# A change to a kernel

A Trainium2 kernel in Tile. Each change is traced through the code before it is run; then its result is given, and at the end why.

## The inputs

From the reference program:

~~~python
D_MODEL = 2048
BATCH = 1
SEQ = 256
DEPTH = 1
DEC_BATCH = 8
DEC_SEQ = 8
PAST_LEN = 2048
PAGE_SIZE = 128
D_MIX = D_MODEL
D_A = D_MIX // 2
A_HEADS = 8
A_EXPAND = 128
A_VDIM = D_A // A_HEADS
FORGET_DIM = A_HEADS * A_EXPAND
C_CONV = D_MIX - D_A
CONV_W = 31
CHUNK = 64
D_FF = 5632
MEM_LEN = 256
XA_HEADS = 4
XA_HDIM = 128
XA_DIM = XA_HEADS * XA_HDIM
D_IN = 2 * FORGET_DIM + 2 * D_A + 2 * C_CONV
EPS = 1e-6
FFN_RES = 0.5
kernel_name = 'hymba_hgrn2_conformer_macaron_step'
_drawn_inputs = setup_inputs
def setup_inputs(seed: int = 0) -> dict:
    key = jax.random.key(seed)
    ks = iter(jax.random.split(key, 48))
    def nrm(shape, scale):
        return scale * jax.random.normal(next(ks), shape, jnp.float32)
    def gain(shape):
        return 1.0 + nrm(shape, 0.05)
    return {
        'x_prompt': nrm((BATCH, SEQ, D_MODEL), 1.0),
        'x_sample': nrm((DEC_BATCH, DEC_SEQ, D_MODEL), 1.0),
        'mem_prompt': nrm((BATCH, MEM_LEN, D_MODEL), 1.0),
        'state_hgrn': nrm((DEPTH, DEC_BATCH, A_HEADS, A_EXPAND, A_VDIM), 0.1),
        'state_conv': nrm((DEPTH, DEC_BATCH, CONV_W - 1, C_CONV), 0.5),
        'cache_mem_k': nrm((DEPTH, DEC_BATCH, MEM_LEN, XA_HEADS, XA_HDIM), 1.0),
        'cache_mem_v': nrm((DEPTH, DEC_BATCH, MEM_LEN, XA_HEADS, XA_HDIM), 1.0),
        'norm_ffn1': gain((DEPTH, D_MODEL)),
        'ffn1_w_gate': nrm((DEPTH, D_MODEL, D_FF), D_MODEL ** -0.5),
        'ffn1_w_up': nrm((DEPTH, D_MODEL, D_FF), D_MODEL ** -0.5),
        'ffn1_w_down': nrm((DEPTH, D_FF, D_MODEL), D_FF ** -0.5),
        'norm_mix': gain((DEPTH, D_MODEL)),
        'w_in': nrm((DEPTH, D_MODEL, D_IN), D_MODEL ** -0.5),
        'hgrn_lb': nrm((DEPTH + 1, FORGET_DIM), 0.5),
        'hgrn_gnorm': gain((DEPTH, A_VDIM)),
        'conv_w': nrm((DEPTH, CONV_W, C_CONV), CONV_W ** -0.5),
        'conv_b': nrm((DEPTH, C_CONV), 0.02),
        'conv_ln_g': gain((DEPTH, C_CONV)),
        'conv_ln_b': nrm((DEPTH, C_CONV), 0.02),
        'w_out': nrm((DEPTH, D_MIX, D_MODEL), D_MIX ** -0.5),
        'norm_xattn': gain((DEPTH, D_MODEL)),
        'norm_mem': gain((DEPTH, D_MODEL)),
        'xattn_wq': nrm((DEPTH, D_MODEL, XA_DIM), D_MODEL ** -0.5),
        'xattn_wk': nrm((DEPTH, D_MODEL, XA_DIM), D_MODEL ** -0.5),
        'xattn_wv': nrm((DEPTH, D_MODEL, XA_DIM), D_MODEL ** -0.5),
        'xattn_wo': nrm((DEPTH, XA_DIM, D_MODEL), XA_DIM ** -0.5),
        'norm_ffn2': gain((DEPTH, D_MODEL)),
        'ffn2_w_gate': nrm((DEPTH, D_MODEL, D_FF), D_MODEL ** -0.5),
        'ffn2_w_up': nrm((DEPTH, D_MODEL, D_FF), D_MODEL ** -0.5),
        'ffn2_w_down': nrm((DEPTH, D_FF, D_MODEL), D_FF ** -0.5),
        'norm_final': gain((D_MODEL,)),
    }
def setup_inputs(seed=0):
    import zlib
    import numpy as np
    out = dict(_drawn_inputs(seed))
    spreads = {}
    factors = {'hgrn_gnorm': 3.158,
     'conv_b': 3.677,
     'conv_ln_b': 7.799,
     'norm_xattn': 8.0,
     'norm_ffn2': 3.359}
    for name, (base, spread) in spreads.items():
        noise = np.random.default_rng([zlib.crc32(name.encode()), seed]).standard_normal(out[name].shape)
        drawn = base * np.exp(spread * noise) if base else spread * noise
        out[name] = __import__('jax').numpy.asarray(drawn.astype(out[name].dtype))
    for name, factor in factors.items():
        out[name] = (out[name] * factor).astype(out[name].dtype)
    return out
~~~

## The kernel

This version passes the check below.

~~~python
import contextlib
import dataclasses
import numpy as np
import concourse.bacc as bacc
import concourse.bass as bass
import concourse.tile as tile
from concourse import bass_utils, mybir
F32 = mybir.dt.float32
F32R = mybir.dt.float32r
U8 = mybir.dt.uint8
AF = mybir.ActivationFunctionType
ALU = mybir.AluOpType
AX = mybir.AxisListType
P = 128
DM = 2048
KT = DM // P
FF = 5632
FT = FF // P
NP = 256
NS = 64
T = NP + NS
NSEQ = 8
TS = 8
NH = 8
NC = 8
TAPS = 31
PAD = TAPS - 1
USEQ = PAD + TS
UW = PAD + NP + NSEQ * USEQ
XH = 4
MEM = 256
XCUTS = ((0, 1), (1, 2), (2, 4), (4, 6), (6, 8), (8, 12), (12, 16))
HEAD = 5
EPS = 1e-6
PARTS = [8, 8, 8, 8, 8, 4]
LEVELS = [(0, T), (1, T), (2, T), (4, T), (8, NP), (16, NP), (32, NP)]
V_NORM = {"ffn1": 0, "mix": 16, "xattn": 32, "mem": 48, "ffn2": 64, "final": 80}
V_LB = 96
V_GN = 112
V_CB = 113
V_LG = 121
V_LBIAS = 129
V_CW = 137
V_TOT = V_CW + TAPS * NC
G_TOT = 2 * 3 * FT + 8 + 48 + 16 + 4 + 4
CRATE = 1.65
def mixer_order():
    convs = [("c", i) for i in range(NC)]
    heads = [("h", i) for i in range(NH)]
    return convs[:1] + [p for pair in zip(convs[1:], heads) for p in pair] + heads[-1:]
def restride(ap, offset, dims):
    base = ap.ap
    return dataclasses.replace(ap, offset=ap.offset + offset, ap=[list(base[0])] + [list(d) for d in dims])
def hymba(tc, A, O):
    nc = tc.nc
    count = [0]
    def tl(pool, shape, dt, tag, bufs):
        count[0] += 1
        return pool.tile(shape, dt, tag=tag, name=f"{tag}_{count[0]}", bufs=bufs)
    def after(ins, first):
        tc.add_manual_dep(
            ins.ins,
            first.ins.name,
            mybir.DependencyInfo(mybir.DependencyClass.NoSync, mybir.DependencyReason.DATA),
            reason="accumulation",
        )
    with (
        tc.tile_pool(name="const", bufs=1) as cp,
        tc.tile_pool(name="main", bufs=1) as mp,
        tc.tile_pool(name="psum", bufs=1, space=bass.MemoryType.PSUM) as pp,
    ):
        def phase(name):
            return tc.tile_pool(name=name, bufs=1, reuse_waits="tile")
        def acc():
            return tl(pp, [P, 512], F32, "acc", 4)
        def sm():
            return tl(pp, [P, 512], F32, "sm", 4)
        vec = cp.tile([P, V_TOT], F32, name="vec")
        x0 = cp.tile([P, KT + T], F32, name="x0")
        xparts = [x0[:, KT:].unsqueeze(1)]
        for k0, k1 in XCUTS[1:]:
            xparts.append(cp.tile([P, k1 - k0, T], F32, name=f"x{k0}"))
        xs = [xp[:, k - k0, :] for (k0, k1), xp in zip(XCUTS, xparts) for k in range(k0, k1)]
        ones = cp.tile([P, P], F32, name="ones")
        ident = cp.tile([P, P], F32, name="ident")
        eps = cp.tile([P, 1], F32, name="eps")
        msk = cp.tile([P, len(LEVELS), T], U8, name="msk")
        vmask = cp.tile([P, NSEQ], F32, name="vmask")
        sel = cp.tile([P, NS], F32, name="sel")
        at = [cp.tile([P, T], F32, name=f"at{i}") for i in range(2)]
        lb = cp.tile([P, NH], F32, name="lb")
        oml = cp.tile([P, NH], F32, name="oml")
        noml = cp.tile([P, NH], F32, name="noml")
        kT = cp.tile([P, XH, MEM], F32, name="kT")
        vM = cp.tile([P, 2, 512], F32, name="vM")
        rmem = cp.tile([P, MEM], F32, name="rmem")
        def norm(name, k):
            c = V_NORM[name] + k
            return vec[:, c : c + 1]
        def split(hi, lo, src):
            nc.scalar.copy(hi, src)
            nc.vector.tensor_tensor(lo, src, hi.bitcast(F32), ALU.subtract)
        def pair(tag, w=T):
            return (tl(mp, [P, w], F32R, tag + "h", 16), tl(mp, [P, w], F32R, tag + "l", 17 if tag == "h" else 16))
        fetched = [0]
        units = []
        upos = [0]
        ahead = [4]
        def load(cuts=(0, 1024)):
            raw = tl(mp, [P, 1024], F32, "raw", 3)
            g, u = divmod(fetched[0], 2)
            for a, b in zip(cuts, cuts[1:]):
                nc.sync.dma_start(raw[:, a:b], A["w"][g, :, u * 1024 + a : u * 1024 + b])
            fetched[0] += 1
            return raw
        def halves():
            units.append((tl(mp, [P, 1024], F32R, "whi", 4), tl(mp, [P, 1024], F32R, "wlo", 4)))
            return units[-1]
        early = []
        def fetch():
            with tc.high_priority():
                raw = early.pop(0) if early else load()
                split(*halves(), raw)
        def unit():
            while len(units) < 2 * G_TOT and len(units) < upos[0] + ahead[0]:
                fetch()
            u = units[upos[0]]
            units[upos[0]] = None
            upos[0] += 1
            return u
        queues = []
        def pump():
            for q in queues:
                q["due"] = q.get("due", 0) + q["rate"]
                while q["due"] >= 1:
                    q["due"] -= 1
                    while q["jobs"]:
                        try:
                            next(q["jobs"][0])
                            break
                        except StopIteration:
                            q["jobs"].pop(0)
        def drain():
            while any(q["jobs"] for q in queues):
                pump()
            queues.clear()
        mms = [0]
        pace = [4]
        def tick(n):
            mms[0] += n
            if mms[0] >= pace[0]:
                mms[0] -= pace[0]
                pump()
        def mm3(out, w, kk, xh, xl, first, last):
            hi = w[0][:, kk * P : (kk + 1) * P]
            lo = w[1][:, kk * P : (kk + 1) * P]
            nc.tensor.matmul(out, hi, xh, start=first, stop=False)
            nc.tensor.matmul(out, hi, xl, start=False, stop=False)
            nc.tensor.matmul(out, lo, xh, start=False, stop=last)
            tick(1)
        def strip(xg, ps, between=None):
            for half in range(2):
                if half and between is not None:
                    between()
                w = unit()
                for kk in range(8):
                    k = half * 8 + kk
                    mm3(ps, w, kk, *xg[k], k == 0, k == KT - 1)
        def root(r, ps, n):
            v = tl(mp, [P, r.shape[-1]], F32, "sq", 2)
            a = sm()[:, : r.shape[-1]]
            nc.scalar.activation(r, ps, AF.Sqrt, bias=eps, scale=1.0 / n)
            nc.scalar.activation(v, ps, AF.Identity, bias=eps, scale=1.0 / n)
            nc.vector.reciprocal(r, r)
            nc.scalar.activation(a, r, AF.Square)
            nc.vector.scalar_tensor_tensor(a, v, -0.5, a, ALU.mult, ALU.mult)
            nc.vector.scalar_tensor_tensor(r, a, 1.5, r, ALU.add, ALU.mult)
        class Stat:
            def __init__(self, tail=False):
                self.n = 0
                self.tail = tail
            def add(self, x):
                if self.n == 0:
                    self.total = tl(mp, [P, T], F32, "ssq", 1)
                    nc.scalar.activation(self.total, x, AF.Square)
                else:
                    s = tl(mp, [P, T], F32, "sq", 2)
                    nc.scalar.activation(s, x, AF.Square)
                    if self.n < KT - 1 or not self.tail:
                        nc.gpsimd.tensor_tensor(self.total, self.total, s, ALU.add)
                    else:
                        self.last = s
                self.n += 1
            def rstd(self):
                ps = sm()
                nc.tensor.matmul(ps[:, :T], ones, self.total, start=True, stop=not self.tail)
                if self.tail:
                    nc.tensor.matmul(ps[:, :T], ones, self.last, start=False, stop=True)
                r = tl(mp, [P, T], F32, "r", 1)
                root(r, ps[:, :T], DM)
                return r
        def scaled_split(k, name, gain=None):
            h, l = pair("xg")
            gain = norm(name, k) if gain is None else gain
            nc.scalar.activation(h, xs[k], AF.Copy, scale=gain)
            nc.vector.scalar_tensor_tensor(l, xs[k], gain, h.bitcast(F32), ALU.mult, ALU.subtract)
            return h, l
        def ffn(pool, xg, root_of, done, setup=None, head=None, close=None):
            def gate(pg, r):
                t = tl(pool, [P, T], F32, "fa", 2)
                nc.vector.tensor_tensor(t, pg[:, :T], r, ALU.mult)
                nc.scalar.activation(t, t, AF.Silu)
                nc.vector.tensor_tensor(t, t, r, ALU.mult)
                return t
            def up(pu, t):
                hp = pair("h")
                h = tl(pool, [P, T], F32, "fb", 2)
                nc.vector.tensor_tensor(h, pu[:, :T], t, ALU.mult)
                split(*hp, h)
                return hp
            for pi, np_ in enumerate(PARTS):
                last_part = pi == len(PARTS) - 1
                hs = []
                if pi == 0 and head is not None:
                    r, strips_ = head(xg)
                    for pg, pu in strips_:
                        t = gate(pg, r)
                        if pu is None:
                            pu = acc()
                            strip(xg, pu[:, :T])
                        hs.append(up(pu, t))
                while len(hs) < np_:
                    if last_part and close is not None:
                        close(len(hs))
                    pg = acc()
                    strip(xg, pg[:, :T])
                    if pi == 0 and not hs:
                        r = root_of()
                    t = gate(pg, r)
                    pu = acc()
                    strip(xg, pu[:, :T])
                    hs.append(up(pu, t))
                w = None
                if last_part and close is not None:
                    close(np_)
                for n in range(KT):
                    if n * np_ % 8 == 0:
                        w = unit()
                    ps = acc()
                    for kk in range(np_):
                        mm3(ps[:, :T], w, n * np_ % 8 + kk, *hs[kk], kk == 0, kk == np_ - 1)
                    nc.vector.scalar_tensor_tensor(xs[n], ps[:, :T], 0.5, xs[n], ALU.mult, ALU.add)
                    if last_part:
                        done(n)
                if pi == 0 and setup is not None:
                    setup(pool)
        def first_strips(xg):
            with tc.manual_schedule():
                nc.gpsimd.memset(ones, 1.0)
                nc.gpsimd.memset(eps, EPS)
                warm = sm()
                for _ in range(8):
                    nc.tensor.matmul(warm[:, :P], ones, ones, start=True, stop=True)
                table = cp.tile([P, 1], F32, name="table")
                nc.scalar.copy(table, eps)
                nc.sync.dma_start(x0, A["x"][:, : KT + T])
                def load_x(i, queue):
                    k0, k1 = XCUTS[i]
                    queue.dma_start(xparts[i].rearrange("p a b -> p (a b)"), A["x"][:, KT + k0 * T : KT + k1 * T])
                load_x(1, nc.scalar)
                nblocks = KT * HEAD
                raws = [load((0, 256, 1024)), load()]
                load_x(2, nc.sync)
                raws.append(load())
                parts = list(range(3, len(XCUTS)))
                sq = []
                def x_tile(k):
                    if k:
                        xg.append(scaled_split(k, "ffn1", x0[:, k : k + 1]))
                    else:
                        h, l = pair("xg")
                        gain = x0[:, :1]
                        nc.vector.tensor_scalar(h, xs[0], gain, None, ALU.mult)
                        nc.vector.scalar_tensor_tensor(l, xs[0], gain, h.bitcast(F32), ALU.mult, ALU.subtract)
                        xg.append((h, l))
                def square(k):
                    if k == 0:
                        sq.append(tl(mp, [P, T], F32, "ssq", 1))
                        nc.scalar.activation(sq[0], xs[0], AF.Square)
                    else:
                        q = tl(mp, [P, T], F32, "sq", 2)
                        nc.scalar.activation(q, xs[k], AF.Square)
                        nc.vector.tensor_tensor(sq[0], sq[0], q, ALU.add)
                def cast(u, a, b):
                    if a == 0:
                        halves()
                    hi, lo = units[u]
                    split(hi[:, a:b], lo[:, a:b], raws[u][:, a:b])
                    if b == 1024:
                        if fetched[0] < nblocks // 8 + 4:
                            raws.append(load())
                        if parts:
                            load_x(parts.pop(0), nc.sync)
                        if len(raws) == 8:
                            nc.sync.dma_start(vec, A["vec"])
                work = []
                for k in range(KT):
                    work.append((k * HEAD, 0, x_tile, (k,)))
                    if k > 2:
                        work.append((k * HEAD + 2, 2, square, (k - 3,)))
                work += [(nblocks - 8 + 2 * k, 2, square, (KT - 3 + k,)) for k in range(3)]
                for u in range(nblocks // 8 + 2):
                    step = 256 if u == 0 else 512 if u == 1 else 1024
                    for a in range(0, 1024, step):
                        work.append((u * 8 + a // P, 1, cast, (u, a, a + step)))
                work.sort(key=lambda z: z[:2])
                ps = [sm() for _ in range(2)] + [acc() for _ in range(HEAD - 2)]
                for i in range(nblocks):
                    while work and work[0][0] <= i + 8:
                        _, _, f, args = work.pop(0)
                        f(*args)
                    if i % 8 == 0:
                        w = units[upos[0]]
                        units[upos[0]] = None
                        upos[0] += 1
                    k = i // HEAD
                    mm3(ps[i % HEAD][:, :T], w, i % 8, *xg[k], k == 0, k == KT - 1)
                while work:
                    _, _, f, args = work.pop(0)
                    f(*args)
                early.extend(raws[len(units) :])
                tot = sm()
                nc.tensor.matmul(tot[:, :T], ones, sq[0], start=True, stop=True)
                r = tl(mp, [P, T], F32, "r", 1)
                root(r, tot[:, :T], DM)
            tc.no_sync_barrier()
            ps.append(None)
            return r, list(zip(ps[::2], ps[1::2]))
        mems = []
        def setup(fp):
            nc.sync.dma_start(ident, A["ident"])
            nc.sync.dma_start(vmask, A["vmask"])
            nc.sync.dma_start(sel, A["sel"])
            for i0 in range(0, len(LEVELS), 3):
                i1 = min(i0 + 3, len(LEVELS))
                t = tl(fp, [P, 3, T], F32, "t4k", 2)
                nc.sync.dma_start(t[:, : i1 - i0], A["msk"][:, i0:i1, :])
                nc.vector.tensor_copy(msk[:, i0:i1, :], t[:, : i1 - i0])
            nc.gpsimd.memset(at[0], 0.0)
            nc.gpsimd.memset(at[1], 0.0)
            l0 = vec[:, V_LB : V_LB + NH]
            l1 = vec[:, V_LB + NH : V_LB + 2 * NH]
            lmax = cp.tile([P, NH], F32, name="lmax")
            le0 = cp.tile([P, NH], F32, name="le0")
            le1 = cp.tile([P, NH], F32, name="le1")
            nc.vector.tensor_tensor(lmax, l0, l1, ALU.max)
            nc.vector.tensor_tensor(le0, l0, lmax, ALU.subtract)
            nc.vector.tensor_tensor(le1, l1, lmax, ALU.subtract)
            nc.scalar.activation(le0, le0, AF.Exp)
            nc.scalar.activation(le1, le1, AF.Exp)
            nc.vector.tensor_tensor(le1, le0, le1, ALU.add)
            nc.vector.reciprocal(le1, le1)
            nc.vector.tensor_tensor(lb, le0, le1, ALU.mult)
            nc.vector.tensor_scalar(oml, lb, -1.0, 1.0, ALU.mult, ALU.add)
            nc.vector.tensor_scalar(noml, lb, 1.0, None, ALU.subtract)
            mtot = tl(fp, [P, 1024], F32, "mtot", 1)
            for g in range(4):
                m = fp.tile([P, 4, MEM], F32, name=f"mem{g}")
                mems.append(m)
                flat = m.rearrange("p a b -> p (a b)")
                nc.sync.dma_start(flat, A["mem"][:, g, :])
                if g == 0:
                    nc.scalar.activation(mtot, flat, AF.Square)
                else:
                    s = tl(fp, [P, 1024], F32, "t4k", 2)
                    nc.scalar.activation(s, flat, AF.Square)
                    nc.gpsimd.tensor_tensor(mtot, mtot, s, ALU.add)
            nc.gpsimd.tensor_tensor(mtot[:, :512], mtot[:, :512], mtot[:, 512:], ALU.add)
            nc.gpsimd.tensor_tensor(mtot[:, :MEM], mtot[:, :MEM], mtot[:, MEM:512], ALU.add)
            ps = sm()
            nc.tensor.matmul(ps[:, :MEM], ones, mtot[:, :MEM], start=True, stop=True)
            root(rmem, ps[:, :MEM], DM)
        with phase("ffn1") as fp:
            stat1 = Stat(True)
            mpairs = []
            def mem_tiles(n):
                for k in range(len(mpairs), n):
                    mx = mems[k // 4][:, k % 4, :]
                    nc.vector.scalar_tensor_tensor(mx, mx, norm("mem", k), rmem, ALU.mult, ALU.mult)
                    mpairs.append(pair("h", MEM))
                    split(*mpairs[k], mx)
            order = contextlib.ExitStack()
            def close(n):
                if n == PARTS[-1]:
                    order.enter_context(tc.manual_schedule(engines={mybir.EngineType.PE}))
                else:
                    mem_tiles(3 * n)
            ffn(fp, [], None, lambda n: stat1.add(xs[n]), setup, first_strips, close)
            mem_tiles(KT)
            pv = [acc() for _ in range(4)]
            xg = []
            for k in range(KT):
                mh, ml = mpairs[k]
                w = unit()
                for mt in range(2):
                    a = slice(mt * P, (mt + 1) * P)
                    for i in range(2):
                        b = slice(i * 512, i * 512 + 512)
                        ps = pv[2 * i + mt]
                        nc.tensor.matmul(ps, mh[:, a], w[0][:, b], start=k == 0, stop=False)
                        nc.tensor.matmul(ps, mh[:, a], w[1][:, b], start=False, stop=False)
                        nc.tensor.matmul(ps, ml[:, a], w[0][:, b], start=False, stop=k == KT - 1)
                if k == 2:
                    r = stat1.rstd()
                    for n in range(KT):
                        t = tl(fp, [P, T], F32, "gt", 2)
                        nc.vector.scalar_tensor_tensor(t, xs[n], norm("mix", n), r, ALU.mult, ALU.mult)
                        hp = pair("xg")
                        split(*hp, t)
                        xg.append(hp)
            for mt in range(2):
                nc.scalar.copy(vM[:, mt, :], pv[mt])
            nc.sync.dma_start(O["mv"], vM)
            kM = tl(fp, [P, 2, 512], F32, "t4k", 2)
            for mt in range(2):
                nc.scalar.copy(kM[:, mt, :], pv[2 + mt])
            nc.sync.dma_start(O["mk"], kM)
            order.close()
        with phase("mixer") as wk:
            def tmp(tag, bufs=2, w=T):
                return tl(wk, [P, w], F32, tag, bufs)
            qpad = wk.tile([P, NSEQ, 32], F32, name="qpad")
            nc.gpsimd.memset(qpad, 0.0)
            dws = [None] * NC
            csum = []
            oc = [None] * KT
            def keys():
                for h in range(XH):
                    ps = sm()
                    for mt in range(2):
                        s = slice(mt * P, (mt + 1) * P)
                        nc.tensor.transpose(ps[:, s], kM[:, mt, h * P : (h + 1) * P], ident)
                    nc.scalar.copy(kT[:, h, :], ps[:, :MEM])
            def conv_in(c):
                u = tl(wk, [P, UW], F32, "u", 3)
                nc.gpsimd.memset(u[:, :PAD], 0.0)
                nc.sync.dma_start(u[:, PAD + NP :], A["conv"][c])
                pa, pb = acc(), acc()
                strip(xg, pa[:, :T])
                if c == 0:
                    keys()
                strip(xg, pb[:, :T])
                us = u[:, PAD + NP :].rearrange("p (s j) -> p s j", j=USEQ)
                sg = tmp("sg", 1)
                nc.scalar.activation(sg, pb[:, :T], AF.Sigmoid)
                nc.vector.tensor_tensor(u[:, PAD : PAD + NP], pa[:, :NP], sg[:, :NP], ALU.mult)
                nc.vector.tensor_tensor(
                    us[:, :, PAD:],
                    pa[:, NP:T].rearrange("p (s j) -> p s j", j=TS),
                    sg[:, NP:].rearrange("p (s j) -> p s j", j=TS),
                    ALU.mult,
                )
                nc.sync.dma_start(O["conv"][c], u[:, NP:])
                return u, us
            def conv_taps(c, u, us):
                dw = tl(mp, [P, T], F32, "hl", 17)
                ds = dw[:, NP:].rearrange("p (s j) -> p s j", j=TS)
                cb = vec[:, V_CB + c : V_CB + c + 1]
                c0 = V_CW + c * TAPS
                wide = restride(vec[:, c0 : c0 + TAPS], 0, [[0, 2], [0, TS], [1, TAPS]])
                for j in range(TAPS):
                    cw = vec[:, c0 + j : c0 + j + 1]
                    if j == 0:
                        nc.vector.tensor_scalar(dw[:, :NP], u[:, :NP], cw, cb, ALU.mult, ALU.add)
                    else:
                        nc.vector.scalar_tensor_tensor(dw[:, :NP], u[:, j : j + NP], cw, dw[:, :NP], ALU.mult, ALU.add)
                    if j % 8 == 7 or j == TAPS - 1:
                        g = j // 8
                        pr = tl(wk, [P, 2, TS, TAPS], F32, "taps", 1)
                        win = restride(us[:, 2 * g : 2 * g + 2, :], 0, [[USEQ, 2], [1, TS], [1, TAPS]])
                        nc.vector.tensor_tensor(pr, win, wide, ALU.mult)
                        yield
                        nc.vector.tensor_reduce(ds[:, 2 * g : 2 * g + 2, :], pr, AX.X, ALU.add)
                    yield
                nc.scalar.activation(dw[:, NP:], dw[:, NP:], AF.Identity, bias=cb)
                dws[c] = dw
                if c == 0:
                    csum.append(tmp("csum", 1))
                    nc.scalar.copy(csum[0], dw)
                else:
                    nc.vector.tensor_tensor(csum[0], csum[0], dw, ALU.add)
            def conv_norm():
                ps = sm()
                nc.tensor.matmul(ps[:, :T], ones, csum[0], start=True, stop=True)
                mu = tmp("mu", 1)
                nc.scalar.mul(mu, ps[:, :T], 1.0 / (NC * P))
                vs = tmp("csum", 1)
                yield
                for c in range(NC):
                    nc.vector.tensor_tensor(dws[c], dws[c], mu, ALU.subtract)
                    if c == 0:
                        nc.scalar.activation(vs, dws[c], AF.Square)
                    else:
                        s = tl(mp, [P, T], F32, "sq", 2)
                        nc.scalar.activation(s, dws[c], AF.Square)
                        nc.vector.tensor_tensor(vs, vs, s, ALU.add)
                    yield
                ps = sm()
                nc.tensor.matmul(ps[:, :T], ones, vs, start=True, stop=True)
                rs = tmp("mu", 1)
                root(rs, ps[:, :T], NC * P)
                yield
                for c in range(NC):
                    nc.vector.tensor_tensor(dws[c], dws[c], rs, ALU.mult)
                    nc.scalar.activation(
                        dws[c],
                        dws[c],
                        AF.Silu,
                        bias=vec[:, V_LBIAS + c : V_LBIAS + c + 1],
                        scale=vec[:, V_LG + c : V_LG + c + 1],
                    )
                    oc[NH + c] = pair("h")
                    split(*oc[NH + c], dws[c])
                    yield
            def head_in(h):
                s0 = tl(wk, [P, NSEQ, P], F32, "t4", 4)
                nc.sync.dma_start(s0, A["s0"][h])
                pf = acc()
                strip(xg, pf[:, :T])
                f = tmp("f")
                nc.scalar.activation(f, pf[:, :T], AF.Sigmoid)
                qk = tl(wk, [P, 2 * T], F32, "qk", 2)
                q, k = qk[:, :T], qk[:, T:]
                nc.scalar.activation(k, f, AF.Identity, bias=oml[:, h : h + 1], scale=noml[:, h : h + 1])
                nc.scalar.activation(f, f, AF.Identity, bias=lb[:, h : h + 1], scale=oml[:, h : h + 1])
                pq = acc()
                strip(xg, pq[:, :T])
                nc.scalar.activation(q, pq[:, :T], AF.Silu)
                late = {}
                hq["jobs"].append(head(h, s0, f, qk, late))
                pi = acc()
                strip(xg, pi[:, :T])
                vT = tmp("vT")
                nc.scalar.copy(vT, pi[:, :T])
                late["v"] = vT
                pg = acc()
                strip(xg, pg[:, :T])
                gt = tmp("gt")
                nc.scalar.activation(gt, pg[:, :T], AF.Silu)
                late["g"] = gt
            def to_tokens(src, tag, bufs):
                ps = sm()
                for b, t0 in enumerate((0, P, T - P)):
                    nc.tensor.transpose(ps[:, b * P : (b + 1) * P], src[:, t0 : t0 + P], ident)
                out = tl(wk, [P, 3, P], F32, tag, bufs)
                nc.scalar.copy(out.rearrange("p a b -> p (a b)"), ps[:, : 3 * P])
                return out
            def head(h, s0, f, qk, late):
                q, k = qk[:, :T], qk[:, T:]
                a = at[h % 2]
                fall = tmp("fall", 2)
                fp = f
                foff = 0
                yield
                yield
                for i, (H, w) in enumerate(LEVELS):
                    g = sm()
                    for b in range(2):
                        s = slice(b * P, (b + 1) * P)
                        nc.tensor.matmul(g[:, s], k[:, s], q[:, s], start=True, stop=True)
                    if w == T:
                        nc.tensor.matmul(g[:, NP:T], k[:, T - P :], q[:, NP:], start=True, stop=True)
                    if H == 0:
                        nc.vector.tensor_tensor(q, q, f, ALU.mult)
                    else:
                        nb = w // (2 * H)
                        dst = restride(qk, H, [[T - H, 2], [2 * H, nb], [1, H]])
                        mul = restride(fp, 0, [[1, 2], [2, nb], [0, H]])
                        nc.vector.tensor_tensor(dst, dst, mul, ALU.mult)
                        nf = fall[:, foff : foff + nb]
                        nc.vector.tensor_tensor(nf, restride(fp, 0, [[2, nb]]), restride(fp, 1, [[2, nb]]), ALU.mult)
                        if H == 4:
                            f8 = foff + NP // 8
                        fp = nf
                        foff += nb
                    if H == 0:
                        nc.vector.copy_predicated(a, msk[:, i, :], g[:, :T])
                    else:
                        nc.vector.copy_predicated(
                            *(restride(z, H, [[2 * H, nb], [1, H]]) for z in (a, msk[:, i, :], g))
                        )
                    yield
                    if h < NH - 1:
                        yield
                f64 = foff - NP // 64
                nc.scalar.copy(
                    restride(qpad.rearrange("p a b -> p (a b)"), 0, [[64, 4], [40, 2], [1, TS]]),
                    restride(q, NP, [[2 * TS, 4], [TS, 2], [1, TS]]),
                )
                ket = to_tokens(k, "ket", 2)
                yield
                vt = to_tokens(late["v"], "vt", 2)
                up = slice(64, P)
                vm = tl(wk, [P, NSEQ, P], F32, "t4", 4)
                for i in range(NSEQ):
                    nc.scalar.activation(vm[up, i, :], vt[up, 2, :], AF.Copy, scale=vmask[up, i : i + 1])
                yield
                px = sm()
                for i2 in range(2):
                    for c in range(4):
                        i = 2 * c + i2
                        rows = slice(32 * c, 32 * c + 32)
                        nc.tensor.matmul(
                            px[rows, :P],
                            qpad[:, i, :],
                            s0[:, i, :],
                            start=i2 == 0,
                            stop=i2 == 1,
                            tile_position=(0, 32 * c),
                        )
                xi = tl(wk, [P, P], F32, "xi", 1)
                nc.scalar.copy(xi, px[:, :P])
                yield
                po = sm()
                first = nc.tensor.matmul(po[:, :P], vt[:, 0, :], a[:, :P], start=True, stop=False, skip_group_check=True)
                def more(*args):
                    after(nc.tensor.matmul(*args, start=False, stop=True, skip_group_check=True), first)
                more(po[:, P:NP], vt[:, 1, :], a[:, P:NP])
                more(po[:, NP:T], vt[:, 2, :], a[:, NP:])
                more(po[:, NP:T], xi, sel)
                yield
                for i in range(NSEQ):
                    nc.scalar.activation(s0[:, i, :], s0[:, i, :], AF.Copy, scale=fall[:, f8 + i : f8 + i + 1])
                pu = [sm(), sm()]
                st = tl(wk, [P, 4, P], F32, "st", 1)
                for c in range(4):
                    rows = slice((c % 2) * 64, (c % 2) * 64 + 64)
                    cs = slice(c // 2 * P, (c // 2 + 1) * P)
                    nc.tensor.matmul(pu[c % 2][:, cs], ket[rows, c // 2, :], vt[rows, c // 2, :], start=True, stop=True)
                yield
                for c in range(4):
                    cs = slice(c // 2 * P, (c // 2 + 1) * P)
                    if c == 0:
                        nc.vector.tensor_copy(st[:, 0, :], pu[0][:, cs])
                    else:
                        nc.vector.scalar_tensor_tensor(
                            st[:, c, :], st[:, c - 1, :], fall[:, f64 + c : f64 + c + 1], pu[c % 2][:, cs], ALU.mult, ALU.add
                        )
                nc.sync.dma_start(O["sp"][h], st[:, 3, :])
                yield
                for c in range(3):
                    s = slice((c + 1) * 64, (c + 2) * 64)
                    more(po[:, s], st[:, c, :], q[:, s])
                yield
                o2 = tmp("vT")
                nc.scalar.activation(o2, po[:, :T], AF.Square)
                yield
                for b in range(2):
                    rows = slice(64 + 32 * b, 96 + 32 * b)
                    ps = sm()
                    nc.tensor.matmul(
                        ps,
                        ket[rows, 2, :],
                        vm[rows, 4 * b : 4 * b + 4, :].rearrange("p a b -> p (a b)"),
                        start=True,
                        stop=True,
                        tile_position=(64 + 32 * b, 0),
                    )
                    so = s0[:, 4 * b : 4 * b + 4, :].rearrange("p a b -> p (a b)")
                    nc.vector.tensor_tensor(so, so, ps, ALU.add)
                nc.sync.dma_start(O["ss"][h], s0)
                ps = sm()
                nc.tensor.matmul(ps[:, :T], ones, o2, start=True, stop=True)
                root(o2, ps[:, :T], P)
                yield
                nc.vector.tensor_tensor(o2, po[:, :T], o2, ALU.mult)
                nc.vector.scalar_tensor_tensor(o2, o2, vec[:, V_GN : V_GN + 1], late["g"], ALU.mult, ALU.mult)
                oc[h] = pair("h")
                split(*oc[h], o2)
            hq = {"rate": 1, "jobs": []}
            cq = {"rate": CRATE, "jobs": []}
            queues.extend([hq, cq])
            for kind, i in mixer_order():
                if kind == "c":
                    cq["jobs"].append(conv_taps(i, *conv_in(i)))
                    if i == NC - 1:
                        cq["jobs"].append(conv_norm())
                else:
                    head_in(i)
            while cq["jobs"]:
                pump()
            stat = Stat(True)
            xg = []
            for part in range(2):
                if part:
                    drain()
                for n in range(KT):
                    ps = acc()
                    w = unit()
                    for kk in range(8):
                        mm3(ps[:, :T], w, kk, *oc[(1 - part) * NH + kk], kk == 0, kk == 7)
                    nc.vector.tensor_tensor(xs[n], ps[:, :T], xs[n], ALU.add)
                    if part:
                        xg.append(scaled_split(n, "xattn"))
                        stat.add(xs[n])
        with phase("xattn") as ap:
            scale = float(128.0**-0.5)
            roots = []
            qs = []
            qms = []
            os_ = []
            pm = ap.tile([P, 1024], F32, name="pm")
            nc.gpsimd.memset(pm, 0.0)
            for h in range(XH):
                qm = ap.tile([P, NSEQ, 32], F32, name=f"qm{h}")
                nc.gpsimd.memset(qm, 0.0)
                qms.append(qm)
            kv = {}
            def load_kv(name, j):
                for g in range(4):
                    t = tl(ap, [P, 1024], F32, "kv", 8)
                    nc.sync.dma_start(t, A[name][j, g])
                    kv[name, j, g] = t
            def exps(ps, out, n, sums):
                mx = tl(ap, [P, n], F32, f"mx{n}", 2)
                nc.vector.tensor_reduce(mx, ps, AX.X, ALU.max)
                nc.vector.tensor_scalar(mx, mx, -scale, None, ALU.mult)
                for j in range(n):
                    nc.scalar.activation(
                        out[:, j, :], ps[:, j, :], AF.Exp, bias=mx[:, j : j + 1], scale=scale, accum_out=sums[:, j : j + 1]
                    )
                nc.vector.reciprocal(sums, sums)
            def qstrip(h):
                ps = acc()
                strip(xg, ps[:, :T], (lambda: roots.append(stat.rstd())) if h == 0 else None)
                q = tl(ap, [P, T], F32, "q", XH)
                nc.vector.tensor_tensor(q, ps[:, :T], roots[0], ALU.mult)
                nc.gpsimd.tensor_copy(
                    restride(qms[h].rearrange("p a b -> p (a b)"), 0, [[128, 2], [40, 4], [1, TS]]),
                    restride(q, NP, [[32, 2], [TS, 4], [1, TS]]),
                )
                qs.append(q)
                os_.append(pair("h"))
            def attend(h):
                for _ in range(5 if h == 0 else 2):
                    yield
                ps = sm()
                for j in range(2):
                    nc.tensor.matmul(
                        ps[:, j * 256 : (j + 1) * 256], qs[h][:, j * P : (j + 1) * P], kT[:, h, :], start=True, stop=True
                    )
                pr = tl(ap, [P, 2, MEM], F32, "pr", 2)
                sums = tl(ap, [P, 2], F32, "sums", 2)
                exps(ps.rearrange("p (a b) -> p a b", a=2), pr, 2, sums)
                for j in range(2):
                    nc.vector.tensor_scalar(pr[:, j, :], pr[:, j, :], sums[:, j : j + 1], None, ALU.mult)
                yield
                yield
                pt = sm()
                for mc in range(2):
                    for j in range(2):
                        nc.tensor.transpose(
                            pt[:, mc * 256 + j * P : mc * 256 + (j + 1) * P], pr[:, j, mc * P : (mc + 1) * P], ident
                        )
                pT = tl(ap, [P, 2, NP], F32, "pT", 2)
                nc.scalar.copy(pT.rearrange("p a b -> p (a b)"), pt)
                yield
                po = sm()
                for mc in range(2):
                    nc.tensor.matmul(
                        po[:, :NP], vM[:, mc, h * P : (h + 1) * P], pT[:, mc, :], start=mc == 0, stop=mc == 1
                    )
                split(os_[h][0][:, :NP], os_[h][1][:, :NP], po[:, :NP])
            def attend_sample(j):
                yield
                yield
                ps = sm()
                for i4 in range(4):
                    for c in range(4):
                        h, i = 2 * j + c // 2, (c % 2) * 4 + i4
                        nc.tensor.matmul(
                            ps[c * 32 : (c + 1) * 32, :MEM],
                            qms[h][:, i, :],
                            kv["ck", j, i // 2][:, ((i % 2) * 2 + c // 2) * MEM : ((i % 2) * 2 + c // 2 + 1) * MEM],
                            start=i4 == 0,
                            stop=i4 == 3,
                            tile_position=(0, c * 32),
                        )
                pr = tl(ap, [P, 1, MEM], F32, "prs", 2)
                sums = tl(ap, [P, 1], F32, "sums1", 2)
                exps(ps[:, :MEM].unsqueeze(1), pr, 1, sums)
                yield
                yield
                pt = sm()
                for mc in range(2):
                    nc.tensor.transpose(pt[:, mc * P : (mc + 1) * P], pr[:, 0, mc * P : (mc + 1) * P], ident)
                nc.vector.tensor_copy(
                    restride(pm, 0, [[P, 8], [40, 4], [1, TS]]), pt[:, :256].rearrange("p (a b c) -> p a b c", a=8, b=4)
                )
                yield
                po = sm()
                for mc in range(2):
                    for i4 in range(4):
                        for c in range(4):
                            i = (c % 2) * 4 + i4
                            b = mc * 512 + c * 128 + i4 * 32
                            v0 = (i % 2) * 512 + mc * 256 + (c // 2) * P
                            nc.tensor.matmul(
                                po[c * 32 : (c + 1) * 32, :P],
                                pm[:, b : b + 32],
                                kv["cv", j, i // 2][:, v0 : v0 + P],
                                start=mc == 0 and i4 == 0,
                                stop=mc == 1 and i4 == 3,
                                tile_position=(0, c * 32),
                            )
                on = tl(ap, [P, P], F32, "on", 1)
                nc.vector.tensor_scalar(on, po[:, :P], sums, None, ALU.mult)
                yield
                pt = sm()
                nc.tensor.transpose(pt[:, :P], on, ident)
                for c in range(2):
                    h = 2 * j + c
                    split(os_[h][0][:, NP:], os_[h][1][:, NP:], pt[:, c * 64 : (c + 1) * 64])
            aq = {"rate": 1, "jobs": []}
            sq = {"rate": 1, "jobs": []}
            queues.extend([aq, sq])
            pace[0] = 2
            load_kv("ck", 0)
            load_kv("cv", 0)
            load_kv("ck", 1)
            load_kv("cv", 1)
            for h in range(XH):
                qstrip(h)
                aq["jobs"].append(attend(h))
                if h % 2:
                    sq["jobs"].append(attend_sample(h // 2))
            drain()
            stat = Stat()
            xg = []
            for n in range(KT):
                if n % 2 == 0:
                    w = unit()
                ps = acc()
                for kk in range(XH):
                    mm3(ps[:, :T], w, n % 2 * 4 + kk, *os_[kk], kk == 0, kk == XH - 1)
                nc.vector.tensor_tensor(xs[n], ps[:, :T], xs[n], ALU.add)
                xg.append(scaled_split(n, "ffn2"))
                stat.add(xs[n])
        with phase("ffn2") as fp:
            prev, stat1 = stat, Stat(True)
            def last(n):
                stat1.add(xs[n])
                nc.scalar.activation(xs[n], xs[n], AF.Copy, scale=norm("final", n))
                if n == 1:
                    warm = cp.tile([P, 1], F32, name="warm")
                    nc.scalar.activation(warm, stat1.total[:, :1], AF.Sqrt)
            ffn(fp, xg, prev.rstd, last)
            r = stat1.rstd()
            for (k0, k1), y in zip(XCUTS, xparts):
                nc.vector.tensor_tensor(y, y, r.unsqueeze(1).to_broadcast([P, k1 - k0, T]), ALU.mult)
                nc.sync.dma_start(O["y"][:, k0:k1, :], y)
def strips(w):
    k, n = w.shape
    a = w.reshape(k // P, P, n // P, P).transpose(2, 1, 0, 3)
    return a.reshape(n // P, P, k)
def downs(w):
    out = []
    f0 = 0
    for np_ in PARTS:
        a = w[f0 * P : (f0 + np_) * P].reshape(np_, P, KT, P).transpose(2, 1, 0, 3)
        g = 16 // np_
        a = a.reshape(KT // g, g, P, np_ * P).transpose(0, 2, 1, 3)
        out.append(a.reshape(KT // g, P, 2048))
        f0 += np_
    return out
def ffn_groups(w_gate, w_up, w_down, head=0):
    g, u, d = strips(w_gate), strips(w_up), downs(w_down)
    out = []
    both = [w[j] for j in range(FT) for w in (g, u)]
    if head:
        a = np.stack(both[:head], axis=1)
        a = a.reshape(P, head, KT, P).transpose(0, 2, 1, 3).reshape(P, -1, 2048)
        out.append(a.transpose(1, 0, 2))
    f0 = 0
    for pi, np_ in enumerate(PARTS):
        out += [w[None] for w in both[max(2 * f0, head) : 2 * (f0 + np_)]]
        out.append(d[pi])
        f0 += np_
    return out
def pack(i):
    f = {k: np.asarray(v) for k, v in i.items()}
    groups = ffn_groups(f["ffn1_w_gate"][0], f["ffn1_w_up"][0], f["ffn1_w_down"][0], HEAD)
    kv = np.concatenate([f["xattn_wv"][0], f["xattn_wk"][0]], axis=1)
    groups.append(kv.reshape(8, 2, P, 1024).transpose(0, 2, 1, 3).reshape(8, P, 2048))
    win = strips(f["w_in"][0])
    for kind, j in mixer_order():
        cols = (32 + j, 40 + j) if kind == "c" else (8 + j, j, 16 + j, 24 + j)
        groups += [win[c : c + 1] for c in cols]
    wout = strips(f["w_out"][0])
    for half in (wout[:, :, 1024:], wout[:, :, :1024]):
        groups.append(half.reshape(8, 2, P, 1024).transpose(0, 2, 1, 3).reshape(8, P, 2048))
    groups.append(strips(f["xattn_wq"][0]))
    wo = strips(f["xattn_wo"][0])
    groups.append(wo.reshape(4, 4, P, 512).transpose(0, 2, 1, 3).reshape(4, P, 2048))
    groups += ffn_groups(f["ffn2_w_gate"][0], f["ffn2_w_up"][0], f["ffn2_w_down"][0])
    w = np.concatenate(groups, axis=0)
    x = np.concatenate([f["x_prompt"][0], f["x_sample"].reshape(NS, DM)], axis=0)
    x = x.T.reshape(KT, P, T).transpose(1, 0, 2).reshape(P, KT * T)
    x = np.concatenate([f["norm_ffn1"].reshape(KT, P).T, x], axis=1)
    mem = np.ascontiguousarray(f["mem_prompt"][0].T.reshape(KT, P, MEM).transpose(1, 0, 2)).reshape(P, 4, 1024)
    def cols(v):
        return v.reshape(-1, P).T
    vec = np.concatenate(
        [cols(f[n]) for n in ("norm_ffn1", "norm_mix", "norm_xattn", "norm_mem", "norm_ffn2", "norm_final")]
        + [cols(f[n]) for n in ("hgrn_lb", "hgrn_gnorm", "conv_b", "conv_ln_g", "conv_ln_b")]
        + [f["conv_w"][0].reshape(TAPS, NC, P).transpose(2, 1, 0).reshape(P, NC * TAPS)],
        axis=1,
    )
    s0 = np.ascontiguousarray(f["state_hgrn"][0].transpose(1, 2, 0, 3))
    buf = np.zeros((NC, P, NSEQ, USEQ), np.float32)
    buf[:, :, :, :PAD] = f["state_conv"][0].reshape(NSEQ, PAD, NC, P).transpose(2, 3, 0, 1)
    ck = f["cache_mem_k"][0].reshape(4, 2, MEM, 2, 2, P).transpose(3, 0, 5, 1, 4, 2)
    cv = f["cache_mem_v"][0].reshape(4, 2, 2, P, 2, 2, P).transpose(4, 0, 3, 1, 2, 5, 6)
    msk = np.zeros((P, len(LEVELS), T), np.float32)
    rows = np.arange(P)[:, None]
    for t0 in (0, P, NP):
        n = min(P, T - t0)
        base = t0 if t0 < NP else T - P
        s = base + rows
        t = t0 + np.arange(n)[None, :]
        for j, (H, wd) in enumerate(LEVELS):
            if t0 >= wd:
                continue
            if H == 0:
                m = s == t
            else:
                m = (s // (2 * H) == t // (2 * H)) & (s % (2 * H) < H) & (t % (2 * H) >= H)
            msk[:, j, t0 : t0 + n] = m
    vmask = np.zeros((P, NSEQ), np.float32)
    for j in range(NSEQ):
        vmask[64 + j * TS : 64 + (j + 1) * TS, j] = 1.0
    sel = np.zeros((P, NS), np.float32)
    for j in range(NS):
        sel[j // 16 * 32 + j % 16, j] = 1.0
    return {
        "w": w,
        "x": x,
        "mem": mem,
        "vec": np.ascontiguousarray(vec),
        "s0": s0,
        "conv": buf.reshape(NC, P, NSEQ * USEQ),
        "ck": np.ascontiguousarray(ck).reshape(2, 4, P, 1024),
        "cv": np.ascontiguousarray(cv).reshape(2, 4, P, 1024),
        "ident": np.eye(P, dtype=np.float32),
        "msk": msk,
        "vmask": vmask,
        "sel": sel,
    }
OUTS = {
    "y": (P, KT, T),
    "sp": (NH, P, P),
    "ss": (NH, P, NSEQ, P),
    "conv": (NC, P, PAD + NSEQ * USEQ),
    "mk": (P, 2, XH * P),
    "mv": (P, 2, XH * P),
}
def kernel(**inputs):
    arrays = {"in_" + k: v for k, v in pack(inputs).items()}
    nc = bacc.Bacc("TRN2", target_bir_lowering=False, num_devices=1, dynamic_dma_scratch_size=1024)
    A = {
        k[3:]: nc.dram_tensor(k, v.shape, mybir.dt.from_np(v.dtype), kind="ExternalInput").ap()
        for k, v in arrays.items()
    }
    O = {k: nc.dram_tensor("out_" + k, s, F32, kind="ExternalOutput").ap() for k, s in OUTS.items()}
    with tile.TileContext(nc) as tc:
        hymba(tc, A, O)
    res = bass_utils.run_bass_kernel_spmd(nc, [arrays], core_ids=[0]).results[0]
    got = {k: np.asarray(res["out_" + k]) for k in OUTS}
    y = got["y"].transpose(2, 1, 0).reshape(T, DM)
    conv = got["conv"]
    cs = conv[:, :, PAD:].reshape(NC, P, NSEQ, USEQ)[:, :, :, TS:]
    return (
        np.ascontiguousarray(y[:NP]).reshape(1, NP, DM),
        np.ascontiguousarray(y[NP:]).reshape(NSEQ, TS, DM),
        got["sp"].reshape(1, 1, NH, P, P),
        np.ascontiguousarray(conv[:, :, :PAD].transpose(2, 0, 1)).reshape(1, 1, PAD, NC * P),
        np.ascontiguousarray(got["mk"].transpose(1, 0, 2)).reshape(1, 1, MEM, XH, P),
        np.ascontiguousarray(got["mv"].transpose(1, 0, 2)).reshape(1, 1, MEM, XH, P),
        np.ascontiguousarray(got["ss"].transpose(2, 0, 1, 3)).reshape(1, NSEQ, NH, P, P),
        np.ascontiguousarray(cs.transpose(2, 3, 0, 1)).reshape(1, NSEQ, PAD, NC * P),
    )
~~~

## The check

Each version is built for the chip and then run in the instruction-level simulator with its race detector on. The run must end, and the outputs must be finite and agree with the reference within bounds. A version can fail by a data race, a semaphore race, a deadlock, NaN or inf, wrong values, a read of memory that it has not written, or a refusal by the build. The simulator fills memory that was never written with NaN and refuses most reads of bytes that still belong to an earlier tile. Tile gives a tile its slot at its first write; tiles of one tag take their slots in the order in which the code first writes them, while other ready work may be reordered; a deadlock over slots is found when the kernel is built.

## Change 1, to the kernel above

~~~diff
--- before.py
+++ after.py
@@ -850,14 +850,52 @@
             prev, stat1 = stat, Stat(True)
             def last(n):
                 stat1.add(xs[n])
-                nc.scalar.activation(xs[n], xs[n], AF.Copy, scale=norm("final", n))
+                if n < KT - 1:
+                    nc.scalar.activation(xs[n], xs[n], AF.Copy, scale=norm("final", n))
                 if n == 1:
                     warm = cp.tile([P, 1], F32, name="warm")
                     nc.scalar.activation(warm, stat1.total[:, :1], AF.Sqrt)
             ffn(fp, xg, prev.rstd, last)
-            r = stat1.rstd()
-            for (k0, k1), y in zip(XCUTS, xparts):
-                nc.vector.tensor_tensor(y, y, r.unsqueeze(1).to_broadcast([P, k1 - k0, T]), ALU.mult)
+            blocks = (0, P, T - P)
+            ps = sm()
+            first = None
+            for src in (stat1.total, stat1.last):
+                for b, t0 in enumerate(blocks):
+                    ins = nc.tensor.matmul(
+                        ps[:, b : b + 1],
+                        src[:, t0 : t0 + P],
+                        ones[:, :1],
+                        start=first is None,
+                        stop=True,
+                        skip_group_check=True,
+                    )
+                    if first is None:
+                        first = ins
+                    else:
+                        after(ins, first)
+            small = [tl(fp, [P, 3], F32, "small", 3) for i in range(3)]
+            s, v, q = small
+            nc.scalar.activation(s, ps[:, :3], AF.Sqrt, bias=eps, scale=1.0 / DM)
+            nc.vector.tensor_scalar(v, ps[:, :3], 1.0 / DM, EPS, ALU.mult, ALU.add)
+            nc.scalar.activation(xs[KT - 1], xs[KT - 1], AF.Copy, scale=norm("final", KT - 1))
+            nc.vector.reciprocal(s, s)
+            nc.vector.tensor_tensor(q, s, s, ALU.mult)
+            nc.vector.scalar_tensor_tensor(q, v, -0.5, q, ALU.mult, ALU.mult)
+            nc.vector.scalar_tensor_tensor(s, q, 1.5, s, ALU.add, ALU.mult)
+            warm = sm()
+            for _ in range(5):
+                nc.tensor.matmul(warm[:, :P], stat1.last[:, :P], ident, start=True, stop=True)
+            pr = sm()
+            for b, cols in enumerate((slice(0, P), slice(0, P), slice(P - NS, P))):
+                nc.tensor.matmul(
+                    pr[:, blocks[b] + cols.start : blocks[b] + P], s[:, b : b + 1].to_broadcast([P, P]), ident[:, cols], start=True, stop=True
+                )
+            r = tl(mp, [P, T], F32, "r", 1)
+            nc.scalar.copy(r, pr[:, :T])
+            for i in (0, 3, 4, 5, 2, 1):
+                (k0, k1), y = XCUTS[i], xparts[i]
+                by = r if i else pr[:, :T]
+                nc.vector.tensor_tensor(y, y, by.unsqueeze(1).to_broadcast([P, k1 - k0, T]), ALU.mult)
                 nc.sync.dma_start(O["y"][:, k0:k1, :], y)
 def strips(w):
     k, n = w.shape
~~~

### Trace

1. The hunks, in order.
 - `last(n)`: the final gain on `xs[n]` is now skipped at `n == 15`; it touches the `xN` tiles.
 - The call `r = stat1.rstd()` and the loop `for (k0, k1), y in zip(XCUTS, xparts)` are removed.
 - New `ps = sm()` receives six one-column matmuls over `stat1.total` and `stat1.last` (tags `ssq`, `sq`), with `blocks = (0, 128, 192)`.
 - New tag `small`, three `[P, 3]` tiles `s, v, q` from `fp`, carries the root arithmetic; the gain of `xs[15]` moves in among it.
 - New `warm = sm()` gets five matmuls that nothing reads.
 - New `pr = sm()` gets three matmuls with a broadcast stationary operand against `ident`.
 - `r` (tag `r`) is copied from `pr`; a loop over `(0, 3, 4, 5, 2, 1)` scales parts of `xparts` and stores `O["y"]`.

2. The moved gain. At n = 0 to 14, `stat1.add(xs[n])` squares the tile and then the gain multiplies it. At n = 15, `stat1.add` squares only, and `self.last = s` since `self.n` is 15 and `tail` is True. Is `xs[15]` scaled twice or never? The line `nc.scalar.activation(xs[KT - 1], xs[KT - 1], AF.Copy, scale=norm("final", KT - 1))` scales it once, after its square was taken. Both accesses are tracked by Tile, so the gain of index 15 is intact.

3. The statistic matmuls. The output is `ps[:, b : b + 1]`, with stationary `src[:, t0 : t0 + P]` (128 partitions by 128 columns) and moving `ones[:, :1]`. Trip 1 (total, b = 0) has `start=True`. Trips 2 and 3 write columns 1 and 2 with `start=False`; trips 4 to 6 revisit the three columns with `last`. Could trip 2 add onto an old value? The Trainium skill's PSUM page says that a starting matmul clears the written bits of the whole 2 KiB bank over the quadrants it writes, and that a later matmul overwrites where the bit is clear. Trip 1 writes all 128 partitions, so columns 1 and 2 are clear and get overwritten, then trips 5 and 6 accumulate. `after(ins, first)` keeps the starting matmul ahead of the rest. Whichever source reaches a column first overwrites and the other adds, so the sum does not depend on their order.

4. Token indices. Column 0 holds tokens 0..127, column 1 tokens 128..255, column 2 tokens 192..319, one per partition. 192 + 128 = 320 = T, so the slice stays inside the tile. `total` sums k = 0..14 and `last` is k = 15; together they give the full sum of squares.

5. Lifetime of `stat1.last`. Tag `sq` has two slots. Does a later tile take that slot before the warm matmuls read it? `root` would draw an `sq` tile, but the call to `rstd` is gone and the new arithmetic draws from `small`. No later `sq` tile is written.

6. The root arithmetic. `s` becomes sqrt(ps/2048 + eps), `v` becomes ps/2048 + EPS, then s = 1/s, q = s*s, q = (v * -0.5) * q, s = (q + 1.5) * s. That is the one Newton step of `root`. Scalar and Vector may both read PSUM; each instruction has at most one PSUM input. Both read one bank, and Tile orders accesses of two engines to one bank within a tensor. Columns 0..2 of `ps` are all written before either read. `small` has three slots for three tiles, so none waits for another.

7. PSUM slots. `sm` has four: `ps`, `warm` and `pr` are the new ones, and the tiles before them belong to finished readers. The five `warm` matmuls each start afresh and read `stat1.last[:, :P]` and `ident`, which `setup` loaded in ffn1. `warm` has no reader and needs none; no cycle over slots arises here.

8. The broadcast matmuls. Stationary `s[:, b : b + 1].to_broadcast([P, P])` gives s[k, b] in every column, and the moving operand is identity columns, so out[m, n] = s[n, b] on every partition. b = 0 writes 0..127 and b = 1 writes 128..255. b = 2 has `cols = slice(64, 128)`, writes 192 + 64 = 256 up to 320, from s[64 + n, 2], which is token 256 + n. All 320 columns are written once. Each has `start=True`; that clears bits and not data, so earlier columns survive. The partition step of the operand is still one row and the column step 0 lies in the free dimension. Values and layout are right.

9. The scale. `r` is a copy of `pr[:, :T]`. For i = 0, `by` is `pr[:, :T]` with y in SBUF, one PSUM input, legal for Vector. For other i, `by` is `r`. Shapes are `[P, k1 - k0, T]`.

10. The store loop by hand. `XCUTS` is (0,1), (1,2), (2,4), (4,6), (6,8), (8,12), (12,16): seven entries, indices 0..6. The trips are:
 - i = 0: k 0..1
 - i = 3: k 4..6
 - i = 4: k 6..8
 - i = 5: k 8..12
 - i = 2: k 2..4
 - i = 1: k 1..2

 The tuple has six numbers. Is index 6 handled elsewhere? The removed `zip` loop was what covered it, and the only remaining line that writes `O["y"]` is `nc.sync.dma_start(O["y"][:, k0:k1, :], y)` inside this loop. So `O["y"][:, 12:16, :]`, 128 × 4 × 320 elements, is never written, though `xs[12]` to `xs[15]` hold gained values in SBUF.

11. What the host sees. `y = got["y"].transpose(2, 1, 0).reshape(T, DM)` takes k = 12..15 as model columns 1536..2047 of every token, in both the first and second outputs. The check's simulator fills never-written memory with NaN, so those columns come back as NaN. No instruction reads those DRAM bytes on the chip, so a refused read inside the run is not what this produces. Should the output buffer start as zeros instead, the same columns would be wrong but finite.

12. Weighing. No race, slot cycle or illegal operand appeared in steps 2 to 9. The missing index 6 is certain on every schedule: a quarter of each `y` row is never stored. The forecast is that the run ends and the output check then meets NaN in columns 1536..2047, with finite wrong values as the lesser possibility.

Verdict before the run: it produces NaN or inf (chance of passing: 2 in 100).

### Result

The version produced NaN or inf.

~~~text
output 0 (1, 256, 2048): relative error nan (under 2e-2 is asked for); farthest at (0, 0, 1536): nan for -0.5483438968658447; 131072 of 524288 elements are not finite
output 1 (8, 8, 2048): relative error nan (under 2e-2 is asked for); farthest at (0, 0, 1536): nan for 1.474281907081604; 32768 of 131072 elements are not finite
output 2 (1, 1, 8, 128, 128): relative error 1.634e-06 (under 2e-2 is asked for); farthest at (0, 0, 7, 81, 80): 1.5223718881607056 for 1.5223636627197266
output 3 (1, 1, 30, 1024): relative error 1.020e-06 (under 2e-2 is asked for); farthest at (0, 0, 8, 464): -2.024317979812622 for -2.024322748184204
output 4 (1, 1, 256, 4, 128): relative error 8.324e-07 (under 2e-2 is asked for); farthest at (0, 0, 110, 2, 35): 2.518946647644043 for 2.518937349319458
output 5 (1, 1, 256, 4, 128): relative error 8.342e-07 (under 2e-2 is asked for); farthest at (0, 0, 10, 0, 45): 4.019673824310303 for 4.019684314727783
output 6 (1, 8, 8, 128, 128): relative error 1.472e-06 (under 2e-2 is asked for); farthest at (0, 2, 5, 51, 97): -1.681573510169983 for -1.6815826892852783
output 7 (1, 8, 30, 1024): relative error 5.694e-07 (under 2e-2 is asked for); farthest at (0, 2, 24, 427): -2.2280032634735107 for -2.2280094623565674
~~~

## Trying a fix

Step 10 found this fault. The farthest element (0, 0, 1536) of outputs 0 and 1 is the first column of k = 12; 131072 = 256 × 512 and 32768 = 64 × 512 elements are columns 1536 to 2047 of every token. The order tuple must also name index 6.

~~~diff
--- before.py
+++ after.py
@@ -893,5 +893,5 @@
             r = tl(mp, [P, T], F32, "r", 1)
             nc.scalar.copy(r, pr[:, :T])
-            for i in (0, 3, 4, 5, 2, 1):
+            for i in (0, 3, 4, 5, 6, 2, 1):
                 (k0, k1), y = XCUTS[i], xparts[i]
                 by = r if i else pr[:, :T]
~~~

With index 6 in the tuple, the seven trips cover k = 0 to 15 once each, so every column of O["y"] is scaled and stored. The trip for index 6 reads r and a [P, 4, T] part already in SBUF and takes no new tile. The part holds xs[15], whose gain comes earlier in the code, so Tile orders the two. Values in the other columns were hidden by the nan error figure; steps 3, 4 and 8 support them. Chance of passing: 94 in 100.

The patched version passed the check.

The pass confirms that the missing index was the whole fault that the check could see: the NaN is gone and all outputs are within bounds. It does so in the simulator; the patched version was not run on a chip. The patch cures the fault, adds one scale and one store, and gives up no part of the change. The moved gain, the `warm` matmuls and the order of the loop were not tested alone.

## Why change 1 failed

The deciding rule comes from the code and the check: an output region that no instruction writes holds no result, and the simulator shows it as NaN. Before the change, `zip(XCUTS, xparts)` took its indices from the table itself, so no entry could be left out.

A chip would be harmed too: the code issues no store for those columns, so a quarter of every `y` row would be whatever the buffer held. What value that is was not run.

The trace in hindsight. The forecast was right. Step 10 decided it by counting the loop indices against `XCUTS`, and step 11 turned the gap into columns of the output. The result settles step 11's doubt about zeros: the unwritten output held NaN in the simulator. The patched version keeps the one-column statistic matmuls, the moved gain and the broadcast matmuls, so its pass, in the simulator only, supports steps 2 to 9. No run showed a second fault.

To carry over. When a change replaces a loop over a whole table by a hand-written index order, check that every index of the table appears once, and follow any missing one to the output columns it alone stores.
